# A change to a kernel

A Trainium2 kernel in Tile. Each change is traced through the code before it is run; then its result is given, and at the end why.

## The inputs

From the reference program:

~~~python
D_MODEL = 1024
BATCH = 1
SEQ = 512
DEPTH = 1
D_MIX = D_MODEL
D_SSM = D_MIX // 2
SSM_GROUP = 16
N_SSM_GROUPS = D_SSM // SSM_GROUP
SSM_STATE = 64
D_ATTN = D_MIX - D_SSM
HEAD_DIM = 64
N_HEADS = D_ATTN // HEAD_DIM
N_KV_HEADS = 2
KV_REP = N_HEADS // N_KV_HEADS
D_KV = N_KV_HEADS * HEAD_DIM
D_IN = D_SSM + D_ATTN + 2 * D_KV
WINDOW = 128
BLOCK = WINDOW
ROPE_THETA = 500000.0
ROPE_DIM = HEAD_DIM // 4
D_FF = ((8 * D_MODEL // 3 + 255) // 256) * 256
RES_HALF = 0.5
EPS = 1e-6
NEG_INF = -1e30
DT_MIN = 1e-3
DT_MAX = 1e-1
kernel_name = "hymba_s5_swa_sink_macaron"
F32 = jnp.float32
~~~

The reference program's inputs, by name, type and shape:

~~~text
x: float32 [1, 512, 1024]
ffn1_norm: float32 [1, 1024]
ffn1_w_gate: float32 [1, 1024, 2816]
ffn1_w_up: float32 [1, 1024, 2816]
ffn1_w_down: float32 [1, 2816, 1024]
mix_norm: float32 [1, 1024]
w_in: float32 [1, 1024, 1280]
ssm_A_re: float32 [1, 32, 64]
ssm_A_im: float32 [1, 32, 64]
ssm_log_dt: float32 [1, 32]
ssm_B_re: float32 [1, 32, 64, 16]
ssm_B_im: float32 [1, 32, 64, 16]
ssm_C_re: float32 [1, 32, 16, 64]
ssm_C_im: float32 [1, 32, 16, 64]
ssm_D: float32 [1, 512]
ssm_w_glu: float32 [1, 512, 512]
ssm_b_glu: float32 [1, 512]
attn_sinks: float32 [1, 8]
ssm_out_norm: float32 [1, 512]
attn_out_norm: float32 [1, 512]
w_out: float32 [1, 1024, 1024]
ffn2_norm: float32 [1, 1024]
ffn2_w_gate: float32 [1, 1024, 2816]
ffn2_w_up: float32 [1, 1024, 2816]
ffn2_w_down: float32 [1, 2816, 1024]
final_norm: float32 [1024]
~~~

## The kernel

This version passes the check below. Parts that the changes do not touch are left out, as marked.

~~~python
from contextlib import ExitStack
import numpy as np
import concourse.bacc as bacc
import concourse.bass as bass
import concourse.tile as tile
from concourse import mybir
from concourse.bass_utils import run_bass_kernel_spmd
F32 = mybir.dt.float32
F32R = mybir.dt.float32r
I32 = mybir.dt.int32
AF = mybir.ActivationFunctionType
ALU = mybir.AluOpType
AX = mybir.AxisListType
P = 128
D = 1024
L = 512
KT = D // P
DFF = 2816
NF = DFF // P
NG = 32
NP = NG // 2
SC = 16
T = 8
NCH = L // T
NH = 8
# ... lines 26 to 45 stand in the diff
PIO2 = [float.fromhex("0x1.92p+0"), float.fromhex("0x1.fb4p-12"), float.fromhex("0x1.4442d18469899p-24")]
def lay_out(inp):
    g = {n: np.asarray(a, dtype=a.dtype) for n, a in inp.items()}
    c = np.ascontiguousarray
    out = {}
    out["xT"] = c(g["x"].reshape(L, D).T.reshape(KT, P, L))
    def wtiles(w):
        k, m = w.shape
# ... lines 54 to 59 left out
    gu = out.pop("wgu2")
    out["wgu2"] = c(gu[:NCL])
    pr = gu[NCL:].reshape((NF - NCL) // 2, 2, 2, P, 2, 4 * P)
    out["wgs2"] = c(pr.transpose(0, 2, 1, 3, 4, 5).reshape((NF - NCL) // 2, 2, 2, P, 8 * P))
    f0 = FGROUPS[2][-1][0]
# ... lines 65 to 68 left out
    out["wu"] = c(wtiles(w_in[:, :512]))
    wq = w_in[:, 512:1024].reshape(D, 2, 4, HD).transpose(0, 2, 1, 3).reshape(D, 512)
    out["wq"] = c(wq.reshape(4, 2, P, 512).transpose(0, 2, 1, 3))
    out["wkv"] = c(w_in[:, 1024:].reshape(2, 4, P, 256).transpose(0, 2, 1, 3))
    out["wglu"] = c(wtiles(g["ssm_w_glu"][0]).reshape(2, 2, P, 4, P).transpose(0, 2, 1, 3, 4).reshape(2, P, 8, P))
    wo = wtiles(g["w_out"][0]).reshape(4, 2, P, 2, 4, P)
    out["wout"] = c(wo.transpose(3, 0, 2, 1, 4, 5).reshape(2, 4, P, 8, P))
    def cols(v):
        return v.reshape(-1, P).T
# ... lines 78 to 81 left out
    def dup(a):
        return np.tile(a.T, (2, 1))
# ... lines 84 to 93 left out
    for g2 in range(2):
# ... lines 95 to 97 left out
    dp = np.zeros((P, NG, SC), np.float32)
# ... lines 99 to 114 left out
class Body:
    def __init__(self, ctx, tc, d, out):
# ... lines 117 to 120 left out
        self.cp = ctx.enter_context(tc.tile_pool(name="cp", bufs=1))
        self.wp = ctx.enter_context(tc.tile_pool(name="wp", bufs=3))
        self.tp = ctx.enter_context(tc.tile_pool(name="tp", bufs=2))
        self.m2p = ctx.enter_context(tc.tile_pool(name="m2p", bufs=43))
        self.pp = ctx.enter_context(tc.tile_pool(name="pp", bufs=8, space=bass.MemoryType.PSUM))
        self.dp = ctx.enter_context(tc.tile_pool(name="dp", bufs=1, space=bass.MemoryType.DRAM))
    def eng(self, key, default="V"):
        nc = self.nc
        return {"V": nc.vector, "G": nc.gpsimd, "A": nc.scalar}[self.engines.get(key, default)]
    def copy(self, key, out, x, default="A"):
# ... lines 131 to 134 left out
    def ps(self, name="ps"):
        return self.pp.tile([P, 512], F32, name=name, tag="ps")
# ... lines 137 to 139 left out
        return (self.wp.tile([P, 1024], F32, name="wraw"), self.wp.tile([P, 1024], F32R, name="whi"),
                self.wp.tile([P, 1024], F32R, name="wlo"))
    def weight_part(self, tiles, src, c0, c1, key=""):
# ... lines 143 to 146 left out
    def weight(self, src, cols, key=""):
        t = self.weight_tiles()
        self.weight_part(t, src, 0, cols, key)
        return t[1][:, :cols], t[2][:, :cols]
    def mm3(self, out, wh, wl, xh, xl, start, stop, **kw):
        mm = self.nc.tensor.matmul
        mm(out, wh, xh, start=start, stop=False, **kw)
        mm(out, wh, xl, start=False, stop=False, **kw)
        mm(out, wl, xh, start=False, stop=stop, **kw)
# ... lines 156 to 167 left out
    def split(self, x):
        nc = self.nc
        hi = self.m2(F32R, "hi")
        nc.scalar.copy(hi, x)
        lo = self.m2(F32R, "lo")
        nc.vector.tensor_tensor(lo, x, hi.bitcast(F32), op=ALU.subtract)
        return hi, lo
    def rsqrt(self, v, n):
# ... lines 176 to 178 left out
        for i in range(3):
# ... lines 180 to 183 left out
            z = self.tiny(n, "rs_y") if i < 2 else self.tp.tile([P, n], F32, name="rs_o", bufs=4)
# ... lines 185 to 187 left out
    def rstd_tok(self, pieces, dim, done):
# ... lines 189 to 193 left out
        def last():
# ... lines 195 to 200 left out
        self.small.append(last)
    def rstd_bcast(self, rtok):
# ... lines 203 to 207 left out
        for n, r in enumerate((hi, lo)):
            dg = self.m2(F32R, "dg")
            nc.vector.tensor_tensor(dg.rearrange("p (t q) -> p t q", t=4),
                                    self.ident.rearrange("p (o q) -> p o q", o=1).broadcast_to([P, 4, P]),
                                    r.bitcast(F32).rearrange("p (t o) -> p t o", o=1).broadcast_to([P, 4, P]),
# ... lines 213 to 215 left out
        nc.scalar.copy(r, pr)
        return r
    class SumSq:
# ... lines 219 to 232 stand in the diff
        nc = self.nc
        self.cst = self.cp.tile([P, 641], F32, name="cst")
        self.gains = self.cp.tile([P, 52], F32, name="gains")
# ... lines 236 to 245 left out
    def start(self):
        nc = self.nc
        self.prenorm(self.g_ffn1)
        self.x = [self.cp.tile([P, 512], F32, name=f"x{k}") for k in range(KT)]
        src = self.d["wgu1"][0]
        ws = [self.weight_tiles() for _ in range(2)]
        cuts = {0: (0, 2), 2: (2, 5), 5: (5, 8)}
        for k in range(KT):
# ... lines 254 to 258 left out
        self.first = [(w[1], w[2]) for w in ws]
    def first_norm(self):
        self.nc.sync.dma_start(self.cst, self.d["cst"])
# ... lines 262 to 268 stand in the diff
        z = self.m2(mybir.dt.bfloat16, "zero")
        nc.vector.memset(z, 0.0)
        nc.scalar.activation(self.tiny(1, "warm"), z[:, 0:1], AF.Silu)
        ps = self.ps("warm")
        for _ in range(8):
            nc.tensor.matmul(ps, z[:, 0:P], z, start=True, stop=True)
    def prenorm(self, g):
        self.xg = []
        self.ss = self.SumSq(self)
        self.next_gain = g
    def prenorm_tile(self, m):
# ... lines 280 to 282 left out
        self.ss.add(self.x[m], last=(m == KT - 1))
    def norm_tok(self):
        self.rstd_tok(self.ss.pieces, D, lambda r: setattr(self, "rtok", r))
# ... lines 286 to 288 left out
    def activate(self, pg, pu):
# ... lines 290 to 298 left out
        return self.split(a)
    def first_pair(self, i, wgu, xg):
        if i == 1:
            ws = self.first
            cuts = [(k, k + 1) for k in range(KT)]
        else:
            ws = [self.weight(wgu[0, gu].rearrange("p k m -> p (k m)"), 1024) for gu in range(2)]
            cuts = [(0, KT - 1), (KT - 1, KT)]
        pair = [self.ps("gu") for _ in range(2)]
        for k0, k1 in cuts:
            if i == 2 and k1 == KT:
# ... lines 310 to 315 left out
    def ffn(self, i, next_gain, extra):
# ... lines 317 to 325 left out
        for gi, (f0, f1) in enumerate(groups):
            acts = []
            pend = []
            for f in range(f0, f1):
# ... lines 330 to 333 left out
                for gu in range(2):
                    wh, wl = self.weight(wgu[f, gu].rearrange("p k m -> p (k m)"), 1024)
# ... lines 336 to 346 left out
                while pend and f >= ready:
                    acts.append(self.activate(*pend.pop(0)))
            last = gi == len(groups) - 1
            if last:
                self.prenorm(next_gain)
            nf = f1 - f0
            for m in range(KT):
                wh, wl = self.weight(wd[m, :, f0:f1].rearrange("p k m -> p (k m)"), nf * P)
                ps = self.ps("dn")
                for j in range(nf):
                    self.mm3(ps, wh[:, j * P:(j + 1) * P], wl[:, j * P:(j + 1) * P], acts[j][0], acts[j][1],
                             j == 0, j == nf - 1)
                nc.vector.scalar_tensor_tensor(self.x[m], ps, 0.5, self.x[m], op0=ALU.mult, op1=ALU.add)
                if last:
# ... lines 361 to 363 left out
        while extra:
            extra.pop(0)()
    def down(self, wd, f0, f1, acts, after):
        nf = f1 - f0
        for m in range(KT):
            wh, wl = self.weight(wd[m, :, f0:f1].rearrange("p k m -> p (k m)"), nf * P)
            ps = self.ps("dn")
            for j in range(nf):
                self.mm3(ps, wh[:, j * P:(j + 1) * P], wl[:, j * P:(j + 1) * P], acts[j][0], acts[j][1],
# ... lines 373 to 375 left out
    def quarters(self):
        nc, cp = self.nc, self.cp
        V, A, G = nc.vector, nc.scalar, nc.gpsimd
        h = []
        def scaled():
            for k in range(KT):
                t = self.m2(name="h")
                if k % 4 < 2:
                    V.scalar_tensor_tensor(t, self.x[k], self.g_ffn2[:, k:k + 1], self.R, op0=ALU.mult, op1=ALU.mult)
                else:
# ... lines 386 to 393 stand in the diff
        names = ("b11", "b21", "b22", "t1", "n2", "t3", "t4")
        self.xq = {n: [t.rearrange("p (k c) -> p k c", k=4) for t in homes[2 * i:2 * i + 2]]
                   for i, n in enumerate(names)}
        def split(n, ks, x, sign):
            hi, lo = (t[:, ks] for t in self.xq[n])
            if sign > 0:
                A.copy(hi, x)
                V.tensor_tensor(lo, x, hi.bitcast(F32), op=ALU.subtract)
            else:
                A.mul(hi, x, -1.0)
                V.scalar_tensor_tensor(lo, x, -1.0, hi.bitcast(F32), op0=ALU.mult, op1=ALU.subtract)
        def sums(ks):
            e, d, t2, t4 = (self.m2(name=n).rearrange("p (k c) -> p k c", k=2) for n in ("qe", "qd", "q2", "q4"))
# ... lines 407 to 415 left out
        def plain(n, row, col):
            for k in range(4):
                split(n, k, h[4 * row + k][col], 1)
        def combos(i):
            for t in todo[i]:
                split(*t)
# ... lines 422 to 424 left out
    def pair_weights(self, j, gu):
        nc = self.nc
        src = self.d["wgs2"][j, gu]
        raw = self.wp.tile([P, 1024], F32, name="wraw")
        nc.sync.dma_start(raw, src[0])
        a = [[raw[:, i * 512:(i + 1) * 512] for i in range(2)], [self.m2(name="wb") for _ in range(2)]]
# ... lines 431 to 433 left out
        add = lambda o, x, y: nc.gpsimd.tensor_tensor(o, x, y, op=ALU.add)
# ... lines 435 to 444 left out
    def pairs(self, js):
        nc = self.nc
        V, A = nc.vector, nc.scalar
# ... lines 448 to 450 left out
        steps = [(j, n) for j in js for n in range(7)]
# ... lines 452 to 458 left out
            hi, lo = parts[i] = [self.wp.tile([P, 1024], F32R, name=x) for x in ("whi", "wlo")]
# ... lines 460 to 463 left out
                self.chained("V", lambda: V.tensor_tensor(lo[:, c], w, hi[:, c].bitcast(F32), op=ALU.subtract))
        for i in range(AHEAD):
            prepare(i)
        for i, (j, n) in enumerate(steps):
# ... lines 468 to 474 left out
            for gu in range(2):
                wh, wl = (t[:, gu * 512:(gu + 1) * 512] for t in (hi, lo))
# ... lines 477 to 479 left out
                xh, xl = self.xq[xs[n]]
# ... lines 481 to 512 left out
    def ffn2(self):
        xg, wgu, wd = self.xg, self.d["wgu2"], self.d["wd2"]
        prep, acts, pend = [], [], []
        for gi, (f0, f1) in enumerate(FGROUPS[2]):
            acts = []
            f = f0
            while f < f1:
# ... lines 520 to 524 left out
                else:
                    got = []
                    for gu in range(2):
                        wh, wl = self.weight(wgu[f, gu].rearrange("p k m -> p (k m)"), 1024)
# ... lines 529 to 546 left out
    def prep_steps(self):
        nc, cp, tp, d = self.nc, self.cp, self.tp, self.d
        V, G = nc.vector, nc.gpsimd
        steps = []
        def step(f):
            steps.append(f)
            return f
        S = self
        def tt(out, a, b, op, eng=None):
# ... lines 556 to 606 left out
        are, aim, ldt = (prm[:, i * NG:(i + 1) * NG] for i in range(3))
# ... lines 608 to 610 left out
        def _():
# ... lines 612 to 620 left out
        def _():
            phi = S.phi
            c1, c2, c3 = PIO2
            K, tmp, k, r = t32("K"), t32("tmp"), t32("kk"), t32("rr")
# ... lines 625 to 638 left out
            at, ck, sk = t32("at"), t32("ck"), t32("sk")
            stt(at, t, -1.0, t, ALU.mult, ALU.max)
            ts(ck, at, -1.0, ALU.mult, 1.0, ALU.add)
            ts(sk, at, -1.0, ALU.mult, 2.0, ALU.add)
            sk2 = t32("sk2")
            tt(sk2, sk, t, ALU.mult)
            x2, sp, cpo, sr = t32("x2"), t32("sp"), t32("cpo"), t32("sr")
            tt(x2, r, r, ALU.mult)
            poly(sp, x2, [1 / 362880, -1 / 5040, 1 / 120, -1 / 6], 1.0)
            tt(sr, sp, r, ALU.mult)
            poly(cpo, x2, [-1 / 3628800, 1 / 40320, -1 / 720, 1 / 24, -0.5], 1.0)
# ... lines 650 to 659 left out
        @step
        def _():
# ... lines 662 to 674 left out
        pr = {n: cp.tile([P, NP], F32, name=f"p_{n}") for n in ("ar", "ai", "er", "c", "s", "zr", "zi")}
        @step
        def _():
            for n, src in (("ar", ar), ("ai", ai), ("er", er), ("c", cs_), ("s", sn_), ("zr", zr), ("zi", zi)):
                v = src.rearrange("p (q g) -> p q g", g=2)
# ... lines 680 to 687 stand in the diff
            return v.rearrange("p (q o) -> p q o", o=1).broadcast_to([P, k, n])
        def half(t, i):
            return t[:, i * 256:(i + 1) * 256].rearrange("p (q c) -> p q c", q=NP)
        @step
        def _():
            sb = S.m2(name="sB")
            nc.sync.dma_start(sb, d["sB"])
            bre, bim = half(sb, 0), half(sb, 1)
            zrb, zib = bc(pr["zr"], SC), bc(pr["zi"], SC)
            t = S.m2(name="tB")
            t2 = S.m2(name="tB2")
            tt(half(t, 0), bre, zrb, ALU.mult, G)
            tt(half(t, 1), bim, zib, ALU.mult, G)
            tt(aB[:, 0, :, 7], half(t, 0), half(t, 1), ALU.subtract, G)
            tt(half(t2, 0), bim, zrb, ALU.mult, G)
            tt(half(t2, 1), bre, zib, ALU.mult, G)
            tt(aB[:, 1, :, 7], half(t2, 0), half(t2, 1), ALU.add, G)
        def chain_b(s):
            def f():
                arb, aib = bc(pr["ar"], SC), bc(pr["ai"], SC)
# ... lines 708 to 710 left out
                tt(half(t, 0), x, arb, ALU.mult, G)
                tt(half(t, 1), y, aib, ALU.mult, G)
                tt(aB[:, 0, :, s], half(t, 0), half(t, 1), ALU.subtract, G)
                tt(half(t2, 0), y, arb, ALU.mult, G)
                tt(half(t2, 1), x, aib, ALU.mult, G)
                tt(aB[:, 1, :, s], half(t2, 0), half(t2, 1), ALU.add, G)
# ... lines 717 to 736 stand in the diff
            cr, ci, nci = S.m2(name="cbr"), S.m2(name="cbi"), S.m2(name="ncbi")
            dd = S.m2(name="sD")
            nc.sync.dma_start(cr, d["sCbd"][:, 0])
# ... lines 740 to 742 left out
            st["ps"] = S.ps("qp")
            st["dd"] = dd
            def mm(q, r, c):
                nc.tensor.matmul(st["ps"][:, q * 32:(q + 1) * 32], aB[:, r, q].rearrange("p s c -> p (s c)"),
                                 c[:, q * 32:(q + 1) * 32], start=(r == 0), stop=(r == 1))
# ... lines 748 to 751 left out
        def toep():
            ps, dd = st["ps"], st["dd"]
            qs = S.m2(name="qs")
# ... lines 755 to 764 stand in the diff
            c2, s2, cs2 = (self.tiny(NP, f"q_{n}") for n in ("c2", "s2", "cs"))
            tt(c2, c, c, ALU.mult)
            tt(s2, s, s, ALU.mult)
# ... lines 768 to 781 left out
        @step
        def _():
# ... lines 784 to 790 left out
            for _ in range(3):
# ... lines 792 to 811 left out
        while n < NCH:
            steps.append(double(n))
            n *= 2
        @step
        def _():
            S.drain()
            S.matC = big("matC").rearrange("p (g s c) -> p g s c", g=NG, s=T)
            pq = [S.m2(name="sC") for _ in range(2)]
            for i in range(2):
                nc.sync.dma_start(pq[i], d["sC"][:, i])
            x0, y0 = S.m2(name="X0"), S.m2(name="Y")
            ts(x0, pq[0], S.sgn, ALU.mult)
            ts(y0, pq[1], -1.0, ALU.mult)
            st["x"] = x0.rearrange("p (g c) -> p g c", c=SC)
            st["y"] = y0.rearrange("p (g c) -> p g c", c=SC)
        def chain_c(j):
            def f():
                arb, aib = bc(ar, SC), bc(ai, SC)
                x, y = st["x"], st["y"]
                xn = S.matC[:, :, T - j]
                t = [S.m2(name=f"tC{i}").rearrange("p (g c) -> p g c", c=SC) for i in range(2)]
# ... lines 833 to 835 left out
                if j < T:
                    t = [S.m2(name=f"tC{i}").rearrange("p (g c) -> p g c", c=SC) for i in range(2)]
                    yn = S.m2(name="Y").rearrange("p (g c) -> p g c", c=SC)
# ... lines 839 to 841 left out
                    st["y"] = yn
                st["x"] = xn
            return f
# ... lines 845 to 861 stand in the diff
        self.kH = [self.m2(F32R, "kH") for _ in range(2)]
        self.kL = [self.m2(F32R, "kL") for _ in range(2)]
        for kv in range(2):
# ... lines 865 to 867 left out
        self.ssq = self.tiny(4, "ssq")
        self.attn = [(self.m2(F32R, "ah"), self.m2(F32R, "al")) for _ in range(4)]
        self.ss_ssm = self.SumSq(self)
# ... lines 871 to 878 stand in the diff
                         k == 0, k == KT - 1)
        def norm(i):
            (self.norm_bcast if i else self.norm_tok)()
        def tok_mm(wname, c, n, nk):
# ... lines 883 to 889 stand in the diff
                    xs = [xg[k][i][:, t * P:(t + 1) * P] for i in range(2)]
                    wsl = slice(kk * n, (kk + 1) * n)
                    o = hold[wname][t][:, 0:n]
                    PE.matmul(o, xs[0], wh[:, wsl], start=(k == 0), stop=False)
                    PE.matmul(o, xs[0], wl[:, wsl], start=False, stop=False)
                    PE.matmul(o, xs[1], wh[:, wsl], start=False, stop=(k == KT - 1))
        def k_out(_):
            for t in range(4):
                r = self.rtok[:, t:t + 1]
                ps = hold["wkv"][t]
                kt = self.tp.tile([P, 2, HD], F32, name="kt", bufs=4)
                A.activation(kt.rearrange("p h e -> p (h e)"), ps[:, 0:P], AF.Copy, scale=r)
                if self.eng(f"v{t}", "A") is A:
# ... lines 903 to 907 left out
        def k_t(_):
            ps = self.ps("tk")
            for t in range(4):
                PE.transpose(ps[:, t * P:(t + 1) * P], ks[t].rearrange("p h e -> p (h e)"), self.ident)
            for kv in range(2):
                rows, other = (slice(r * 64, r * 64 + 64) for r in (kv, 1 - kv))
                hi = self.kH[kv].bitcast(F32)
                A.copy(self.kH[kv][rows], ps[rows])
                A.copy(self.kH[kv][other], ps[rows])
                V.tensor_tensor(self.kL[kv][rows], ps[rows], hi[rows], op=ALU.subtract)
        def q_out(t):
# ... lines 919 to 922 left out
            A.activation(q.rearrange("p h e -> p (h e)"), hold["wq"][t], AF.Copy, scale=hold["rq"][:, t:t + 1])
            self.apply_rope(q, t, NH)
            qs[t] = q
        def q_t(t):
            ps = self.ps("tq")
            for j in range(4):
                PE.transpose(ps[:, j * P:(j + 1) * P], qs[t][:, 2 * j:2 * j + 2].rearrange("p h e -> p (h e)"),
                             self.ident)
            self.qT[t] = [self.m2(F32R, "qT") for _ in range(2)]
            e, src = self.eng(f"ql{t}"), ps
            if e is G:
                src = self.m2(name="qraw")
                A.copy(src, ps)
            for kv, qT in enumerate(self.qT[t]):
                rows, other = (slice(r * 64, r * 64 + 64) for r in (kv, 1 - kv))
                A.copy(qT[rows], ps[rows])
                e.tensor_tensor(qT[other], src[rows], qT[rows].bitcast(F32), op=ALU.subtract)
        wt, po = {}, {}
# ... lines 941 to 947 stand in the diff
                c = ((m % 2) * 4 + k) * P
                src = (self.s2, self.attn)[half][k]
                self.mm3(ps, w[0][:, c:c + P], w[1][:, c:c + P], src[0], src[1], k == 0, k == 3)
        def ssm_add(m):
            t = self.m2(name="ot")
            V.tensor_tensor(t, po[0, m], self.Rs, op=ALU.mult)
            self.eng(f"w{m}", "G").tensor_tensor(self.x[m], t, self.x[m], op=ALU.add)
        def attn_add(m):
# ... lines 956 to 959 left out
            self.eng(f"x{m}").tensor_tensor(self.x[m], t, self.x[m], op=ALU.add)
            self.prenorm_tile(m)
        run = {"U": u_mm, "R": norm, "u": lambda m: self.u_out(m, pu[m]), "l": self.u_load,
               "K": lambda c: tok_mm("wkv", c, 256, 4), "C": lambda c: tok_mm("wq", c, 512, 2),
               "k": k_out, "t": k_t, "q": q_out, "P": self.ssm_state, "L": self.load_matT, "Q": q_t, "S": self.scores, "E": self.softmax, "T": self.probs_t, "V": self.values, "O": self.attn_out,
               "Y": self.ssm_out, "Z": self.ssm_out_t, "G": self.glu, "N": self.ssm_rstd, "D": self.ssm_split,
               "M": self.attn_rstd, "W": lambda m: out_half(0, m), "X": lambda m: out_half(1, m), "w": ssm_add,
               "x": attn_add}
        for step in ORDER.split():
            run[step[0]](int(step[1]))
    def u_out(self, m, ps):
        u = self.m2(name="u")
        self.nc.vector.tensor_tensor(u.rearrange("p (s n) -> p s n", s=T), ps.rearrange("p (n s) -> p s n", s=T),
                                     self.R.rearrange("p (n s) -> p s n", s=T), op=ALU.mult)
        self.nc.sync.dma_start(self.du[m * P:(m + 1) * P], u)
    def u_load(self, h):
        duv = self.du.rearrange("(g c) (s n) -> s c g n", c=SC, s=T)
        U = self.cp.tile([P, 16, NCH], F32, name="U", tag="u4", bufs=2)
        for s in range(T):
            self.nc.sync.dma_start(U[s * SC:(s + 1) * SC], duv[s][:, h * 16:(h + 1) * 16])
        self.U[h] = U
    def apply_rope(self, t, tt, nh):
        V = self.eng(f"rope{nh}{tt}")
        cc = self.rope[:, tt, 0:16].rearrange("p (o e) -> p o e", o=1).broadcast_to([P, nh, 16])
# ... lines 984 to 987 left out
        V.tensor_tensor(b[:, :, 0:8], t[:, :, 8:16], sn[:, :, 0:8].broadcast_to([P, nh, 8]), op=ALU.mult)
        V.tensor_tensor(b[:, :, 8:16], t[:, :, 0:8], sn[:, :, 8:16].broadcast_to([P, nh, 8]), op=ALU.mult)
        V.tensor_tensor(t[:, :, 0:16], a, b, op=ALU.add)
    def ssm_state(self, h):
        nc = self.nc
        V, G, PE = nc.vector, nc.gpsimd, nc.tensor
        U = self.U[h]
# ... lines 995 to 1004 stand in the diff
        V.tensor_tensor(t[0], pv[0], ec, op=ALU.mult)
        V.tensor_tensor(t[1], pv[1], es, op=ALU.mult)
        V.tensor_tensor(t[2], pv[1], ec, op=ALU.mult)
        V.tensor_tensor(t[3], pv[0], es, op=ALU.mult)
        zr, zi = self.m2(name="zr"), self.m2(name="zi")
        self.eng(f"zr{h}", "G").tensor_tensor(zr, t[0], t[1], op=ALU.add)
        self.eng(f"zi{h}", "G").tensor_tensor(zi, t[2], t[3], op=ALU.subtract)
        wr, wi = self.m2(name="wr"), self.m2(name="wi")
        V.tensor_tensor_scan(wr, rho, zr, 0.0, op0=ALU.mult, op1=ALU.add)
        V.tensor_tensor_scan(wi, rho, zi, 0.0, op0=ALU.mult, op1=ALU.add)
        t = [self.m2(name=f"ro{i}") for i in range(4)]
        for i, (w, e) in enumerate(((wr, ec), (wi, es), (wr, es), (wi, ec))):
            self.eng(f"ro{h}{i}", "VG"[i % 2]).tensor_tensor(t[i], w, e, op=ALU.mult)
        tv = [a.rearrange("p (q n) -> p q n", q=8) for a in t]
        self.S[h] = []
        for i in range(2):
# ... lines 1021 to 1024 left out
            qs = slice(4 * i, 4 * i + 4)
            for g2 in range(2):
                ip = slice(g2 * 64, g2 * 64 + 64)
                for c, op in enumerate((ALU.subtract, ALU.add)):
                    self.eng(f"s{h}{i}{g2}{c}").tensor_tensor(sv[c * 64:c * 64 + 64, :, g2, 1:], tv[2 * c][ip, qs, :-1],
                                                              tv[2 * c + 1][ip, qs, :-1], op=op)
    def ssm_out(self, h):
        nc = self.nc
        A, V, PE = nc.scalar, nc.vector, nc.tensor
        U = self.U[h]
        yg = self.cp.tile([P, T, 8, SC], F32, name="yg", tag="u4", bufs=2)
        for i in range(2):
            ps = self.ps("py")
            for g4 in range(4):
                for m2 in range(2):
# ... lines 1040 to 1046 stand in the diff
                         ps.rearrange("p (g s c) -> p g s c", g=4, s=T), AF.Gelu_apprx_tanh)
        self.yg = getattr(self, "yg", {})
        self.yg[h] = yg
    def ssm_out_t(self, h):
        nc = self.nc
        A, V, PE = nc.scalar, nc.vector, nc.tensor
# ... lines 1053 to 1056 left out
        for j in range(2):
            ps = self.ps("ty")
            for s4 in range(4):
                s = j * 4 + s4
                PE.transpose(ps[:, s4 * P:(s4 + 1) * P], yg[:, T - 1 - s].rearrange("p g c -> p (g c)"), self.ident)
            pv = ps.rearrange("p (s m n) -> p s m n", s=4, m=2)
            for m2 in range(2):
# ... lines 1064 to 1066 left out
                key = f"{h}{j}{m2}"
                self.copy("yh" + key, sv(hi), pv[:, :, m2])
                self.copy("y" + key, sv(y), pv[:, :, m2], "V")
                self.eng("yl" + key).tensor_tensor(lo, y, hi.bitcast(F32), op=ALU.subtract)
# ... lines 1071 to 1077 stand in the diff
            self.mm3(ps, self.wg[0][:, c:c + P], self.wg[1][:, c:c + P], self.ys[k][0], self.ys[k][1], k == 0, k == 3)
        sg = self.m2(name="sg")
        nc.scalar.activation(sg, ps, AF.Sigmoid, bias=self.b_glu[:, m:m + 1])
        y2 = self.m2(name="y2")
        self.eng(f"y2{m}").tensor_tensor(y2.rearrange("p (n s) -> p s n", s=T), self.y[m].rearrange("p (s n) -> p s n", s=T),
                                sg.rearrange("p (s n) -> p s n", s=T), op=ALU.mult)
        self.ss_ssm.add(y2, last=(m == 3))
# ... lines 1085 to 1100 left out
    def scores(self, i):
        b, half = divmod(i, 2)
        nc = self.nc
        V, PE = nc.vector, nc.tensor
        W = P if b == 0 else 2 * P
        k0 = max(b - 1, 0) * P
        mask = self.mask[:, 2 * P - W:]
        tiny = lambda n: self.tp.tile([P, 4], F32, name=n, bufs=6)
        mx = tiny("mx")
        sc = []
        for pr in range(2):
            ps = self.ps("sc")
            for j in range(2):
                h = HEADS[half * 4 + pr * 2 + j]
# ... lines 1115 to 1117 left out
                PE.matmul(o, q, self.kH[kv][:, k0:k0 + 256], start=True, stop=False)
# ... lines 1119 to 1127 left out
        V.tensor_tensor(m, mx, sink, op=ALU.max)
        V.tensor_scalar(ng, m, -1.0, None, op0=ALU.mult)
        V.tensor_tensor(ds, sink, m, op=ALU.subtract)
        self.sc[i] = (sc, ng, ds)
    def softmax(self, i):
        b, half = divmod(i, 2)
        nc = self.nc
        V, A = nc.vector, nc.scalar
        W = P if b == 0 else 2 * P
# ... lines 1137 to 1148 left out
        V.tensor_tensor(den, sums, es, op=ALU.add)
# ... lines 1150 to 1153 left out
    def probs_t(self, i):
        b, half = divmod(i, 2)
        nc = self.nc
        nk = 1 if b == 0 else 2
        W = nk * P
# ... lines 1159 to 1169 left out
    def values(self, b):
        nc = self.nc
        V, A, PE = nc.vector, nc.scalar, nc.tensor
        nk = 1 if b == 0 else 2
        k0 = max(b - 1, 0)
        po = self.ps("po")
        for n, h in enumerate(HEADS):
            pt = self.pts[2 * b + n // 4][(n % 4) // 2]
            kv = h // 4
            for kb in range(nk):
                c = ((n % 2) * nk + kb) * P
                PE.matmul(po[:, n * HD:(n + 1) * HD], pt[:, c:c + P], self.v[:, k0 + kb, kv * HD:(kv + 1) * HD],
                          start=(kb == 0), stop=(kb == nk - 1))
        ya = self.m2(name="ya")
        V.tensor_tensor(ya.rearrange("p (h e) -> p h e", h=NH), po.rearrange("p (h e) -> p h e", h=NH),
                        self.rec[b].rearrange("p (h o) -> p h o", o=1).broadcast_to([P, NH, HD]), op=ALU.mult)
        A.activation(self.m2(name="sq"), ya, AF.Square, accum_out=self.ssq[:, b:b + 1])
# ... lines 1187 to 1190 left out
        ps = self.ps("ty")
# ... lines 1192 to 1200 left out
    def tail_weights(self, half):
        nc = self.nc
        wd = self.d["wdt"]
        nf = wd.shape[0]
        cs = slice(half * 512, (half + 1) * 512)
        raws = []
        for j in range(0, nf, 2):
            raws.append(self.wp.tile([P, 2, 512], F32, name="wraw"))
# ... lines 1209 to 1215 stand in the diff
        for i, (hi, lo) in enumerate(homes):
            raw = raws[i]
            self.chained("A", lambda: nc.scalar.activation(hi, raw, AF.Copy, scale=0.5))
            self.chained("V", lambda: nc.vector.scalar_tensor_tensor(lo, raw, 0.5, hi.bitcast(F32), op0=ALU.mult,
                                                                     op1=ALU.subtract))
            for jj in range(2):
                self.tail_w[0][2 * i + jj][half] = hi[:, jj]
                self.tail_w[1][2 * i + jj][half] = lo[:, jj]
    def tail(self, f0, acts):
# ... lines 1225 to 1227 left out
        gb = self.cp.tile([P, D], F32, name="gb", tag="u4", bufs=2)
# ... lines 1229 to 1231 left out
        for tb in range(2):
            for c in range(2):
# ... lines 1234 to 1244 left out
                else:
                    xt[tb, c] = self.m2(name="xt")
                    nc.scalar.copy(xt[tb, c], ps)
# ... lines 1248 to 1258 left out
        acc = None
        xs = []
        for m in range(KT):
# ... lines 1262 to 1264 left out
            sq = self.m2(name="sq")[:, 0:256]
# ... lines 1266 to 1268 left out
            if m == 0:
                acc = sq
# ... lines 1271 to 1305 left out
        step = {PR_AT: rstd_t, PRB_AT: bcast_t}
# ... lines 1307 to 1346 left out
    out = [nc.dram_tensor("out0", (KT, P, 256), F32, kind="ExternalOutput").ap(),
           nc.dram_tensor("out1", (2, P, D), F32, kind="ExternalOutput").ap()]
# ... lines 1349 to 1359 left out
~~~

## The check

Each version is built for the chip and then run in the instruction-level simulator with its race detector on. The run must end, and the outputs must be finite and agree with the reference within bounds. A version can fail by a data race, a semaphore race, a deadlock, NaN or inf, wrong values, a read of memory that it has not written, or a refusal by the build. The simulator fills memory that was never written with NaN and refuses most reads of bytes that still belong to an earlier tile. Tile gives a tile its slot at its first write; tiles of one tag take their slots in the order in which the code first writes them, while other ready work may be reordered; a deadlock over slots is found when the kernel is built.

## Change 1, to the kernel above

~~~diff
--- before.py
+++ after.py
@@ -26,20 +26,22 @@
 HD = 64
 HALF = 8
 EPS = 1e-6
-FGROUPS = {1: ((0, 6), (6, 12), (12, 17), (17, 22)), 2: ((0, 4), (4, 10), (10, 14), (14, 18), (18, 22))}
+FGROUPS = {1: ((0, 6), (6, 12), (12, 17), (17, 22)), 2: ((0, 6), (6, 12), (12, 18), (18, 22))}
 HEADS = [0, 1, 4, 5, 2, 3, 6, 7]
 TAIL_EARLY = 0
 PR_AT = (0, 0, 1)
 PRB_AT = (0, 1, 3)
-NCL = 4
+NCL = 6
 AHEAD = 2
-PREP = (1, 1, 0)
+WAHEAD = 2
+GAP = 4
+PREP = (0, 1, 1, 1, 0)
 SCALED = -1.0 / 8192.0
 RND = 12582912.0
-ORDER = ("R0 U0 U1 R1 u0 u1 l0 U2 U3 u2 u3 P0 l1 K0 P1 K1 k0 C0 t0 L0 C1 C2 C3 q0 q3 Y0 q2 q1 Q2 Y1 Z0 Q0 Q1 "
-         "S4 S0 Q3 E4 S5 S1 S2 E0 E1 S3 E2 T0 Z1 E5 E3 S6 E6 T1 G0 G1 T2 T5 G2 V0 G3 N0 T3 S7 E7 T4 V1 T6 O0 "
-         "D0 V2 T7 D1 D2 D3 V3 W0 M0 O1 W1 O2 W2 M1 O3 W3 X0 W4 N1 w2 W5 w0 X1 X2 X3 X4 W6 x0 w1 x1 w4 w3 w5 "
-         "X5 X6 x2 w6 W7 x3 X7 x4 w7 x5 x6 x7")
+ORDER = ("R0 U0 U1 R1 u0 u1 l0 U2 K0 P0 U3 u2 u3 K1 k0 l1 L0 C0 P1 t0 L1 C1 Y0 C2 Z0 C3 q0 q3 q2 q1 Q2 Y1 Q0 "
+         "Q1 S4 S0 Q3 E4 S5 S1 S2 E0 E1 S3 E2 T0 Z1 E5 E3 S6 E6 T1 G0 G1 T2 T5 G2 V0 G3 N0 T3 S7 E7 T4 V1 T6 "
+         "O0 D0 V2 T7 D1 D2 D3 V3 W0 M0 O1 W1 O2 W2 M1 O3 W3 X0 W4 N1 w2 W5 w0 X1 X2 X3 X4 W6 x0 w1 x1 w4 w3 "
+         "w5 X5 X6 x2 w6 W7 x3 X7 x4 w7 x5 x6 x7")
 ENGINES = ("higlu1=G hiout00=G loglu1=G loout00=G lowq3=G pt01=V pt11=V pt20=A pt21=V pt30=A pt31=V pt41=V "
            "pt51=V ql1=G ql3=G y001=A y011=A yh000=V yh100=V yh101=V yh111=V yl000=G yl010=G yl110=G zi0=V zi1=V "
            "zr0=V zr1=V ro00=V ro01=V ro02=V ro03=V ro10=V ro11=V ro12=V ro13=V")
@@ -219,14 +221,14 @@
         def __init__(self, b):
             self.b, self.acc, self.n = b, None, 0
             self.pieces = []
-        def add(self, x, last=False):
+        def add(self, x, last=False, eng=None):
             b = self.b
             sq = b.m2(name="sq")
             b.nc.scalar.activation(sq, x, AF.Square)
             if self.acc is None:
                 self.acc = sq
             else:
-                b.nc.gpsimd.tensor_tensor(self.acc, self.acc, sq, op=ALU.add)
+                (eng or b.nc.gpsimd).tensor_tensor(self.acc, self.acc, sq, op=ALU.add)
             if last:
                 self.pieces = [self.acc]
     def consts(self):
@@ -262,7 +264,7 @@
         self.ones_r = self.cp.tile([P, P], F32R, name="ones_r")
         self.nc.vector.tensor_copy(self.ones_r, self.ones)
         for k in range(KT):
-            self.ss.add(self.x[k], last=(k == KT - 1))
+            self.ss.add(self.x[k], last=(k == KT - 1), eng=self.nc.vector)
         self.norm_tok()
     def warm_up(self):
         nc = self.nc
@@ -386,8 +388,9 @@
                     A.activation(t, self.x[k], AF.Copy, scale=self.g_ffn2[:, k:k + 1])
                     G.tensor_tensor(t, t, self.R, op=ALU.mult)
                 h.append((t[:, 0:256], t[:, 256:512]))
-        big = [cp.tile([P, 4, 1024], F32R, name="xq", tag="big", bufs=2) for _ in range(2)]
-        homes = [b[:, i] for b in big for i in range(4)]
+        big = cp.tile([P, 4, 1024], F32R, name="xq", tag="big")
+        half = [cp.tile([P, 2, 1024], F32R, name="xh", tag="half", bufs=2) for _ in range(2)]
+        homes = [b[:, i] for b in (big, *half) for i in range(b.shape[1])]
         homes += [cp.tile([P, 1024], F32R, name="xr", tag="rce", bufs=3) for _ in range(3)]
         homes += [cp.tile([P, 1024], F32R, name="xu", tag="u4", bufs=2) for _ in range(2)]
         homes += [cp.tile([P, 1024], F32R, name="xx")]
@@ -680,8 +683,10 @@
                 for g2 in range(2):
                     V.tensor_copy(pr[n][g2 * 64:g2 * 64 + 64], v[g2 * 64:g2 * 64 + 64, :, g2])
         def big(name):
-            return cp.tile([P, 4096], F32, name=name, tag="big", bufs=2)
-        S.big = big
+            return cp.tile([P, 4096], F32, name=name, tag="big")
+        def half_tile(name):
+            return cp.tile([P, 2048], F32, name=name, tag="half", bufs=2)
+        S.half_tile = half_tile
         aB = big("aB").rearrange("p (r q s c) -> p r q s c", r=2, q=NP, s=T)
         def bc(v, n):
             k = v.shape[1]
@@ -717,20 +722,20 @@
             return f
         for s in range(T - 2, -1, -1):
             steps.append(chain_b(s))
-        mv = big("matV")
-        S.matV = [mv[:, r * 2048:(r + 1) * 2048] for r in range(2)]
+        S.matV = [half_tile("matV").rearrange("p (r x) -> p r x", r=2) for _ in range(2)]
         def matv(r, q4):
             def f():
                 ps = S.ps("tV")
                 for i in range(4):
                     q = q4 * 4 + i
                     nc.tensor.transpose(ps[:, i * P:(i + 1) * P], aB[:, r, q].rearrange("p s c -> p (s c)"), S.ident)
-                (nc.scalar.copy if q4 % 2 else V.tensor_copy)(S.matV[r][:, q4 * 512:(q4 + 1) * 512], ps)
+                (nc.scalar.copy if q4 % 2 else V.tensor_copy)(S.matV[q4 // 2][:, r, q4 % 2 * 512:(q4 % 2 + 1) * 512], ps)
             return f
+        steps += [lambda: None] * GAP
         for r in range(2):
             for q4 in range(4):
                 steps.append(matv(r, q4))
-        dz = S.dp.tile([SC, NG, 15, SC], F32, name="dz")
+        dz = S.dp.tile([2, SC, 15, NG // 2, SC], F32, name="dz")
         st = {}
         @step
         def _():
@@ -755,10 +760,12 @@
             tt(qs, ps, dd, ALU.add)
             z = S.m2(name="zero")
             V.memset(z, 0.0)
-            nc.sync.dma_start(dz[:, :, T:].rearrange("c g b e -> c g (b e)"),
-                              z[0:SC, 0:112].rearrange("p (o x) -> p o x", o=1).broadcast_to([SC, NG, 112]))
+            for h in range(2):
+                nc.sync.dma_start(dz[h, :, T:].rearrange("c b g e -> c b (g e)"),
+                                  z[0:SC, 0:256].rearrange("p (o x) -> p o x", o=1).broadcast_to([SC, T - 1, 256]))
             for s in range(T):
-                nc.sync.dma_start(dz[:, :, s], qs[s * SC:(s + 1) * SC].rearrange("p (g e) -> p g e", g=NG))
+                nc.sync.dma_start(dz[:, :, s].rearrange("h c g e -> c h (g e)"),
+                                  qs[s * SC:(s + 1) * SC].rearrange("p (h x) -> p h x", h=2))
         S.dz = dz
         S.rho, S.ec, S.es = (cp.tile([P, NP, NCH], F32, name=n, tag="rce", bufs=3) for n in ("rho", "ec", "es"))
         def square(c, s):
@@ -845,17 +852,18 @@
         for j in range(1, T + 1):
             steps.append(chain_c(j))
         return steps
-    def load_matT(self, _):
-        self.matT = self.big("matT").rearrange("p (g x) -> p g x", g=NG)
-        zv = self.dz.rearrange("c g b e -> c g (b e)")
+    def load_matT(self, h):
+        t = self.half_tile("matT")
+        self.matT[h] = t.rearrange("p (s g c) -> p s g c", s=T, g=NG // 2)
+        zv = self.dz[h].rearrange("c b g e -> c (b g e)")
         for j in range(T):
-            self.nc.sync.dma_start(self.matT[j * SC:(j + 1) * SC], zv[:, :, j * SC:(j + T) * SC])
+            self.nc.sync.dma_start(t[j * SC:(j + 1) * SC], zv[:, j * 256:(j + T) * 256])
     def mixing(self):
         nc, d = self.nc, self.d
         V, A, G, PE = nc.vector, nc.scalar, nc.gpsimd, nc.tensor
         xg = self.xg
         self.du = self.dp.tile([512, 512], F32, name="du")
-        self.U = {}
+        self.U, self.matT = {}, {}
         self.S = {}
         pu, pq, qs, ks, hold = {}, [], {}, {}, {}
         self.v = self.m2(name="v").rearrange("p (t c) -> p t c", t=4)
@@ -871,8 +879,21 @@
         self.s2, self.y2 = [None] * 4, []
         self.y = [None] * 4
         self.ys = [None] * 4
+        names = {"U": lambda m: (f"u{m}", d["wu"][m]), "K": lambda c: (f"wkv{c}", d["wkv"][c]),
+                 "C": lambda c: (f"wq{c}", d["wq"][c]), "G": lambda m: (f"glu{m // 2}", d["wglu"][m // 2]),
+                 "W": lambda m: (f"out0{m // 2}", d["wout"][0, m // 2]),
+                 "X": lambda m: (f"out1{m // 2}", d["wout"][1, m // 2])}
+        srcs = dict(names[step[0]](int(step[1])) for step in ORDER.split() if step[0] in names)
+        need, got = list(srcs), {}
+        def fetch(key):
+            at = list(srcs).index(key)
+            while need and list(srcs).index(need[0]) < at + WAHEAD:
+                n = need.pop(0)
+                got[n] = self.weight(srcs[n].rearrange("p k m -> p (k m)"), 1024, n)
+            return got.pop(key)
+        self.fetch = fetch
         def u_mm(m):
-            wh, wl = self.weight(d["wu"][m].rearrange("p k m -> p (k m)"), 1024, f"u{m}")
+            wh, wl = fetch(f"u{m}")
             pu[m] = self.ps("pu")
             for k in range(KT):
                 self.mm3(pu[m], wh[:, k * P:(k + 1) * P], wl[:, k * P:(k + 1) * P], xg[k][0], xg[k][1],
@@ -883,7 +904,7 @@
             key = (wname, c)
             if c == 0:
                 hold[wname] = [self.ps("pt") for _ in range(4)]
-            wh, wl = self.weight(d[wname][c].rearrange("p k m -> p (k m)"), 1024, f"{wname}{c}")
+            wh, wl = fetch(f"{wname}{c}")
             for kk in range(nk):
                 k = c * nk + kk
                 for t in range(4):
@@ -941,7 +962,7 @@
         def out_half(half, m):
             key = (half, m // 2)
             if key not in wt:
-                wt[key] = self.weight(d["wout"][half, m // 2].rearrange("p k m -> p (k m)"), 1024, f"out{half}{m // 2}")
+                wt[key] = fetch(f"out{half}{m // 2}")
             w = wt[key]
             ps = po[half, m] = self.ps("ow")
             for k in range(4):
@@ -995,10 +1016,9 @@
         pv = [self.ps("pv") for _ in range(2)]
         for r in range(2):
             for qq in range(8):
-                q = h * 8 + qq
                 for g2 in range(2):
                     PE.matmul(pv[r][g2 * 64:(g2 + 1) * 64, qq * 64:(qq + 1) * 64],
-                              self.matV[r][:, q * P + g2 * 64:q * P + g2 * 64 + 64],
+                              self.matV[h][:, r, qq * P + g2 * 64:qq * P + g2 * 64 + 64],
                               U[:, 2 * qq + g2], start=True, stop=True)
         ec, es, rho = (t[:, h * 8:(h + 1) * 8].rearrange("p q n -> p (q n)") for t in (self.ec, self.es, self.rho))
         t = [self.m2(name=f"ri{i}") for i in range(4)]
@@ -1040,7 +1060,7 @@
                     gg = m2 * 8 + i * 4 + g4
                     g = h * 16 + gg
                     o = ps[m2 * 64:(m2 + 1) * 64, g4 * P:(g4 + 1) * P]
-                    PE.matmul(o, U[:, gg], self.matT[:, g], start=True, stop=False)
+                    PE.matmul(o, U[:, gg], self.matT[h][:, :, gg], start=True, stop=False)
                     PE.matmul(o, self.S[h][m2][:, gg - m2 * 8], self.matC[:, g].rearrange("p s c -> p (s c)"),
                               start=False, stop=True)
             A.activation(yg[:, :, i * 4:(i + 1) * 4].rearrange("p s g c -> p g s c"),
@@ -1071,7 +1091,7 @@
     def glu(self, m):
         nc = self.nc
         if m % 2 == 0:
-            self.wg = self.weight(self.d["wglu"][m // 2].rearrange("p k m -> p (k m)"), 1024, f"glu{m // 2}")
+            self.wg = self.fetch(f"glu{m // 2}")
         ps = self.ps("glu")
         for k in range(4):
             c = ((m % 2) * 4 + k) * P
@@ -1209,7 +1229,7 @@
             nc.sync.dma_start(raws[-1], wd[j:j + 2, :, cs].rearrange("j p c -> p j c"))
         if half == 0:
             self.tail_w = [[None, None] for _ in range(nf)], [[None, None] for _ in range(nf)]
-            b = self.cp.tile([P, 2, 2, 2, 512], F32R, name="tailw", tag="big", bufs=2)
+            b = self.cp.tile([P, 2, 2, 2, 512], F32R, name="tailw", tag="big")
             homes = [[b[:, n, i] for n in range(2)] for i in range(nf // 2)]
         else:
             homes = [[self.wp.tile([P, 2, 512], F32R, name=n) for n in ("whi", "wlo")] for _ in raws]
~~~

### Trace

1. Hunks in order.
- `FGROUPS[2]` becomes four groups, `NCL` 4→6, with `WAHEAD`, `GAP`, a longer `PREP` and a new `ORDER`.
- `SumSq.add` takes an engine, and `first_norm` passes Vector.
- `quarters` takes one "big" tile and two "half" tiles.
- `big` has the pool default of one slot; `half_tile` is 2048 fp32 with two slots.
- `matV` is split by h, and four empty steps are added.
- `dz` becomes `[2, 16, 15, 16, 16]`, with a new fill and new loads.
- `load_matT(h)` fills one half per call.
- `fetch` issues mixing weights one ahead.
- `ssm_state`, `ssm_out`, `glu`, `out_half` and `tail_weights` follow.

2. FFN2 shapes. The groups are 0-6, 6-12, 12-18 and 18-22. With `NCL = 6`, `wgu2` holds 6 blocks and `wgs2` holds (22-6)/2 = 8 pairs, so the reshape divides. The first group is wholly classic; the others contain 3, 3 and 2 pairs. Down weight width is at most 6*128 = 768 of 1024. The tail starts at 18 as before with nf = 4, giving two homes. The loop lines that select pairs are left out.

3. Do 12 activation tiles in the first FFN2 group exhaust m2 (43 slots)? Live are 16 `xg` parts, 8 `h`, up to 8 sums and 2k activation parts, plus temporaries. If activation k stalls, PE can still run three more pairs on the eight PSUM banks, which reaches f = 5 once k is 2 and frees `xg`. Exhaustion before k = 2 would need more than 16+8+8+4 tiles plus temporaries. No cycle is shown, though the exact temporaries are hidden.

4. Homes in `quarters`: 4 + 2 + 2 + 3 + 2 + 1 = 14, which is 7 names times 2. Bytes per partition are 16 KiB for big and 2*8 KiB for half, or 32 KiB; the old two big tiles were also 32 KiB. Space does not grow.

5. Slots of "big": `aB`, then `matC`, then `xq`, then `tailw`. `aB` is last read by the `qp` matmuls, steps before `S.matC = big("matC")` is first written. `matC` is last read in Y1, before FFN2. `tailw` needs the slot holding b11 and b21; formerly it could have used the slot with b22 and t1. All these names are products of each pair in `steps = [(j, n) for j in js for n in range(7)]`, so both tiles live to the last pair. The call site of `tail_weights` is left out.

6. Slots of "half": first writes are `matV[0]` (q4=0), `matV[1]` (q4=2), `matT` 0, `matT` 1, then the `xh` tiles. ORDER reads "K0 P0 U3 u2 u3 K1 k0 l1 L0 C0 P1 t0 L1". P0 reads only `self.matV[h]` with h=0, so its slot is free before L0 in code; P1 precedes L1. Y0 and Y1 come after L0 and L1 and release `matT` before `xh`.

7. `matV` indices. q = q4*4+i, and q4 in 0..1 covers q 0..7, written to `matV[0][:, r, 0:1024]`. The read `qq * P + g2 * 64` is the former h*8+qq with the h part removed. At q4=3, i=3, q=15 lands at column 512+384 = 896 of `matV[1]`, and the reader's qq=7 starts at 896. These agree.

8. `dz`. The zero fill writes b = 8..14 for both h: 7*256 from `z[0:SC, 0:256]` broadcast to `[16, 7, 256]`. Row s copies 512 columns of `qs` as h, 256; old column g*16+e equals h*256 + local. All 15 b values are therefore written. `load_matT` reads `zv[:, j*256:(j+T)*256]`: j=0 gives b 0..7, j=3 gives 3..10, and j=7 gives 7..14, ending at 3840, the row size. Each read is 2048 wide, matching `t`. Block s is b = j+s, the same Toeplitz value as before. The tile comes from the DRAM pool, so Tile orders its writes and reads.

9. `self.matT[h][:, :, gg]` has shape [128, 8, 16] with step 256 on s, and the output `o` is [64, 128]. Is the operand legal? The moving count is 8*16 = 128, equal to the output's; partitions come from dim 0 and later dims are element steps, as the Trainium skill's SBUF page requires. The order s, c matches `matC[:, g]` after its rearrange. Local index gg runs 0..15. The remaining doubt is whether the builder wants the same rank on both sides; no printed line decides this.

10. `fetch`. Names in order of use: u0 u1 u2 wkv0 u3 wkv1 wq0..3 glu0 glu1 out00 out01 out10 out02 out11 out12 out03 out13. Each call issues its own name and the next. With three slots, tile k has a slot once all tiles up to k-3 are released. First trips: fetch u0 issues u0 and u1; u1 issues u2; u2 issues wkv0 after U0's reads in code. The out weights outlive their next fetch, so these need care: X0 issues out02, with out00 released (last W1, earlier); W4 issues out11, with out01 released (W3, earlier); X2 issues out12, with out10 released (X1); X4 issues out03, with out02 released (W5); W6 issues out13, with out11 released (X3). Every release precedes in code. Each name is popped once because of `wt` and `m % 2 == 0`.

11. PSUM in the new order. pu2 (1) + wkv (4) + pv (2) + pu3 (1) = 8 banks of 8 at U3. `pv` is freed by Vector products that need nothing later, and u2, u3 then free pu2, pu3. After `k0` frees wkv, C0 holds 4, and P1, t0, Y0 and Z0 rotate through the other 4. No cycle.

12. Data order. l0 reads rows 0..255 from u0, u1; l1 follows u2, u3. Y0 has U0, S0, L0; Z0 follows Y0 and precedes G0. `u4` holds U0 and U1 when `yg` is first written, but the second round of U0 matmuls uses its own PSUM bank and does not wait for that write, so the slot frees. Every W, X, w and x index 0..7 still appears.

13. Vector accumulation of `sq` reads and writes SBUF only, legally. The empty steps only shift pacing; remaining steps drain at `while extra`. How `PREP` is indexed is left out.

14. Weighing. No fault is established. The riskiest access is the strided 3-D moving operand of `matT`, closed for values by equal counts and matching (s, c) order, and for slots by P0 before L0 and P1 before L1. Hidden call sites and the builder's rank rule leave some doubt; the forecast is a pass.

Verdict before the run: it passes the check (chance of passing: 82 in 100).

### Result

The version passed the check. It also gave the right result on a Trainium2 chip.

## Why change 1 passed

A near version deadlocked:

~~~text
DeadlockException: Deadlock detected!
Tile matT_3927 (needed by I-3928, InstDMACopy from kernel.py::852) is waiting for a slot of tag 'big' of pool 'cp' (bufs=2); all of that tag's slots are held by matC_1917, matV_176.
Tile pv_3780 (needed by I-3782, InstMatmult from kernel.py::1000) is waiting for a slot of tag 'ps' of pool 'pp' (bufs=8); all of that tag's slots are held by pt_3472, pt_3473, pt_3474, pt_3475, pt_3746, pt_3747, pt_3748, pt_3749.
Tile whi_4900 (needed by I-4903, InstTensorCopy from kernel.py::132) is waiting for a slot of tag 'whi' (without tag= or offset=, a tile's tag is its name) of pool 'wp' (bufs=3); all of that tag's slots are held by whi_4478, whi_4551, whi_4794.
[cut]
~~~

From that version to this one (the hunks that bear on the fault; 15 others are left out):

~~~diff
--- before.py
+++ after.py
@@ -27,18 +27,20 @@
 HALF = 8
 EPS = 1e-6
-FGROUPS = {1: ((0, 6), (6, 12), (12, 17), (17, 22)), 2: ((0, 4), (4, 10), (10, 14), (14, 18), (18, 22))}
+FGROUPS = {1: ((0, 6), (6, 12), (12, 17), (17, 22)), 2: ((0, 6), (6, 12), (12, 18), (18, 22))}
 HEADS = [0, 1, 4, 5, 2, 3, 6, 7]
 TAIL_EARLY = 0
 PR_AT = (0, 0, 1)
 PRB_AT = (0, 1, 3)
-NCL = 4
+NCL = 6
 AHEAD = 2
-PREP = (1, 1, 0)
+WAHEAD = 2
+GAP = 4
+PREP = (0, 1, 1, 1, 0)
 SCALED = -1.0 / 8192.0
 RND = 12582912.0
-ORDER = ("R0 U0 U1 R1 K0 u0 u1 l0 U2 U3 u2 u3 P0 l1 K1 C0 P1 k0 t0 C1 L0 C2 C3 q0 q3 Y0 q2 q1 Q2 Y1 Z0 Q0 Q1 "
-         "S4 S0 Q3 E4 S5 S1 S2 E0 E1 S3 E2 T0 Z1 E5 E3 S6 E6 T1 G0 G1 T2 T5 G2 V0 G3 N0 T3 S7 E7 T4 V1 T6 O0 "
-         "D0 V2 T7 D1 D2 D3 V3 W0 M0 O1 W1 O2 W2 M1 O3 W3 X0 W4 N1 w2 W5 w0 X1 X2 X3 X4 W6 x0 w1 x1 w4 w3 w5 "
-         "X5 X6 x2 w6 W7 x3 X7 x4 w7 x5 x6 x7")
+ORDER = ("R0 U0 U1 R1 u0 u1 l0 U2 K0 P0 U3 u2 u3 K1 k0 l1 L0 C0 P1 t0 L1 C1 Y0 C2 Z0 C3 q0 q3 q2 q1 Q2 Y1 Q0 "
+         "Q1 S4 S0 Q3 E4 S5 S1 S2 E0 E1 S3 E2 T0 Z1 E5 E3 S6 E6 T1 G0 G1 T2 T5 G2 V0 G3 N0 T3 S7 E7 T4 V1 T6 "
+         "O0 D0 V2 T7 D1 D2 D3 V3 W0 M0 O1 W1 O2 W2 M1 O3 W3 X0 W4 N1 w2 W5 w0 X1 X2 X3 X4 W6 x0 w1 x1 w4 w3 "
+         "w5 X5 X6 x2 w6 W7 x3 X7 x4 w7 x5 x6 x7")
 ENGINES = ("higlu1=G hiout00=G loglu1=G loout00=G lowq3=G pt01=V pt11=V pt20=A pt21=V pt30=A pt31=V pt41=V "
            "pt51=V ql1=G ql3=G y001=A y011=A yh000=V yh100=V yh101=V yh111=V yl000=G yl010=G yl110=G zi0=V zi1=V "
@@ -718,6 +723,5 @@
         for s in range(T - 2, -1, -1):
             steps.append(chain_b(s))
-        mv = big("matV")
-        S.matV = [mv[:, r * 2048:(r + 1) * 2048] for r in range(2)]
+        S.matV = [half_tile("matV").rearrange("p (r x) -> p r x", r=2) for _ in range(2)]
         def matv(r, q4):
             def f():
@@ -846,9 +853,10 @@
             steps.append(chain_c(j))
         return steps
-    def load_matT(self, _):
-        self.matT = self.big("matT").rearrange("p (g x) -> p g x", g=NG)
-        zv = self.dz.rearrange("c g b e -> c g (b e)")
+    def load_matT(self, h):
+        t = self.half_tile("matT")
+        self.matT[h] = t.rearrange("p (s g c) -> p s g c", s=T, g=NG // 2)
+        zv = self.dz[h].rearrange("c b g e -> c (b g e)")
         for j in range(T):
-            self.nc.sync.dma_start(self.matT[j * SC:(j + 1) * SC], zv[:, :, j * SC:(j + T) * SC])
+            self.nc.sync.dma_start(t[j * SC:(j + 1) * SC], zv[:, j * 256:(j + T) * 256])
     def mixing(self):
         nc, d = self.nc, self.d
~~~

The easiest break is a cycle over PSUM slots in the new order of mixing steps, and the `ORDER` line closes it. K0 fills four "ps" slots with `hold["wkv"]`, and only k0's readers release them. The passing order is "K1 k0 l1 L0 C0 P1", so those four slots can empty before C0 takes four and P1's two `pv` come. The code gives eight "ps" slots, and by the rule stated under the check first writes of one tag go in code order.

The near version has "K1 C0 P1 k0". Its message shows exactly this: `pv_3780` waits while eight `pt` tiles, two groups of four, hold every slot. Why k0 cannot run first is likely the m2 tag. P1's `ri` tiles are first written before `self.v`, whose write in k0 is likely in left-out lines. They wait for `pv`, so `v` waits too.

The other two waits look downstream. `matT_3927` needs the slot of `matV_176`, which the stuck P1 still has to read; `whi_4900` waits for one of three `whi` tiles whose numbers come after that of the stuck `pv_3780`; their readers are not shown. The version here also splits `matT` and `matV` into halves that share the two slots of tag "half", so L0 needs only P0's release of `matV[0]`. Whether that split alone would have ended the deadlock: not run.

The trace in hindsight. Step 11 decided it: 1+4+2+1 = 8 banks at U3, and k0 frees wkv before C0. Its "`pv` is freed by Vector products that need nothing later" leaves out that those products need m2 slots. Step 6 closed the half slots with P0 before L0.

Step 10 is false in "Each call issues its own name and the next": only the first call issues two tiles; later calls issue one, the next, and the last issues none. Its slot list recounts correctly.

Step 3 rested partly on hidden temporaries, and steps 2, 5 and 13 met left-out lines. The result settles the open doubts: the rank of the `matT` operand, the m2 supply, the "big" tail tile and the `PREP` indexing all hold.

To carry over. When steps are reordered over a shared PSUM tag, count the slots held at each new step, and check that the reader releasing a held group does not itself wait for the step needing its slots or for work behind that step, counting also the first-write order of other shared tags that the reader writes.
